# A change to a kernel

A Trainium2 kernel in raw Bass. Each change is traced through the code before it is run; then its result is given, and at the end why.

## The inputs

From the reference program:

~~~python
D_MODEL = 1024
BATCH = 1
SEQ = 128
DEPTH = 2
DEC_BATCH = 1
DEC_SEQ = 512
PAST_LEN = 256
GRID_W = 64
Q_BLOCK = 128
ROPE_THETA = 10000.0
EPS = 1e-6
N_MOD = 6
HEAD_DIM = 64
MIX_W = D_MODEL
MLA_HEADS = 6
MLA_NOPE = 32
MLA_ROPE = 32
MLA_V = 64
KV_RANK = 128
GQA_HEADS = 6
GQA_KV_HEADS = 2
GQA_GROUP = GQA_HEADS // GQA_KV_HEADS
DIFF_HEADS = 4
DIFF_QK = 32
DIFF_V = 64
MLA_W = MLA_HEADS * MLA_V
GQA_W = GQA_HEADS * HEAD_DIM
DIFF_W = DIFF_HEADS * DIFF_V
IN_SIZES = (MLA_HEADS * (MLA_NOPE + MLA_ROPE), KV_RANK, MLA_ROPE,
            GQA_HEADS * HEAD_DIM, GQA_KV_HEADS * HEAD_DIM, GQA_KV_HEADS * HEAD_DIM,
            DIFF_HEADS * 2 * DIFF_QK, DIFF_HEADS * 2 * DIFF_QK, DIFF_HEADS * DIFF_V)
IN_COLS = sum(IN_SIZES)
N_GROUPS = 4
EXPERTS_PER_GROUP = 4
N_EXPERTS = N_GROUPS * EXPERTS_PER_GROUP
TOP_K = 2
D_FF_EXPERT = 256
kernel_name = 'hybrid_diffusion_prefix_trunk_step'
~~~

The reference program's inputs, by name, type and shape:

~~~text
x_prompt: float32 [1, 128, 1024]
x_sample: float32 [1, 512, 1024]
c: float32 [1, 1024]
cache_mla_ckv: float32 [1, 2, 256, 128]
cache_mla_krope: float32 [1, 2, 256, 32]
cache_gqa_k: float32 [1, 2, 256, 2, 64]
cache_gqa_v: float32 [1, 2, 256, 2, 64]
cache_diff_k: float32 [1, 2, 256, 4, 2, 32]
cache_diff_v: float32 [1, 2, 256, 4, 64]
c_ctx: float32 [1024]
norm1_g: float32 [2, 1024]
norm2_g: float32 [2, 1024]
w_mod: float32 [2, 1024, 6144]
b_mod: float32 [2, 6144]
w_in: float32 [2, 1024, 1952]
mla_kv_norm_g: float32 [2, 128]
mla_w_uk: float32 [2, 128, 6, 32]
mla_w_uv: float32 [2, 128, 6, 64]
gqa_q_norm_g: float32 [2, 64]
gqa_k_norm_g: float32 [2, 64]
diff_lambda: float32 [2, 4, 32]
diff_norm_g: float32 [2, 64]
w_out: float32 [2, 1024, 1024]
moe_w_group: float32 [2, 1024, 4]
moe_b_group: float32 [2, 4]
moe_w_router: float32 [2, 1024, 16]
moe_b_router: float32 [2, 16]
moe_w_gate: float32 [2, 16, 1024, 256]
moe_w_up: float32 [2, 16, 1024, 256]
moe_w_down: float32 [2, 16, 256, 1024]
final_norm_g: float32 [1024]
~~~

## The kernel

This version passes the check below. Parts that the changes do not touch are left out, as marked.

~~~python
from contextlib import ExitStack, nullcontext
import numpy as np
import concourse.bass as bass
from concourse import mybir
F32 = mybir.dt.float32
I32 = mybir.dt.int32
ALU = mybir.AluOpType
ACT = mybir.ActivationFunctionType
AX = mybir.AxisListType
P = 128
D = 1024
KC = D // P
DEPTH = 2
T_CTX, T_LAT, PAST = 128, 512, 256
NT = (T_CTX + T_LAT) // P
EPS = 1e-6
GRID_W = 64
ROPE_THETA = 10000.0
RANK = 128
HM, HG, GKV, GJ, HD = 6, 6, 2, 3, 4
FF = 256
# ... lines 22 to 30 stand in the diff
KCOL = [0, 128, 768, 256, 384, 512, 640]
SEEN = [0, 1, 3, 4, 5, 6]
KEYS = NU * P
# ... lines 34 to 48 left out
    return 512 + 128 * (u - 6), 576 + 128 * (u - 6)
WO_COLS = [(0, 384), (384, 768), (768, 1024)]
# ... lines 51 to 66 stand in the diff
SLOT_AT = {u[:3]: u[3] for u in USES}
USE_BEFORE = [max((h for h in range(g) if USES[h][3] == u[3]), default=None) for g, u in enumerate(USES)]
USE_CUM = [16 * sum({"moe": 0, "out": 4}.get(v[0], 1) for v in USES[:g + 1] if v[3] == u[3])
           for g, u in enumerate(USES)]
def trunk(nc, a, o):
# ... lines 72 to 77 left out
    with ctx:
        def sb(name, cols, dt=F32):
            return ctx.enter_context(nc.sbuf_tensor(name, [P, cols], dt))
        def sem(name):
            return ctx.enter_context(nc.semaphore(name))
        x = sb("x", NT * D)
        hT_region = sb("hT_region", KC * NT * P)
        ring = sb("ring", RING * 4096)
        arena = sb("arena", 6 * KEYS + NU * 768 + NT * D)
        qT = sb("qT", 2 * D)
# ... lines 88 to 108 left out
        cond_e = sb("cond_e", KC * 2)
        silu_c = sb("silu_c", KC * 2)
# ... lines 111 to 134 stand in the diff
        slot = [ring[:, s * 4096:(s + 1) * 4096] for s in range(RING)]
        kT = arena[:, 0:6 * KEYS].rearrange("p (j n) -> p j n", j=6)
        V0 = 6 * KEYS
        V = arena[:, V0:V0 + NU * 768].rearrange("p (u n) -> p u n", u=NU)
        Q0 = V0 + NU * 768
# ... lines 140 to 150 stand in the diff
               for s in range(2)]
        y_in = [[v[:, 1024 * k:1024 * (k + 1)] for k in range(2)]
                for v in (hT_region[:, 0:2048], hT_region[:, 2048:4096], arena[:, V0 + 4 * 768:V0 + 4 * 768 + 2048],
                          arena[:, Q0 + D:Q0 + 3 * D], arena[:, Q0 + 3 * D:Q0 + 5 * D])]
# ... lines 155 to 170 left out
        hidT = [work[:, 1024 + 256 * s:1024 + 256 * (s + 1)].rearrange("p (c n) -> p c n", c=2)
# ... lines 172 to 174 left out
        inv9 = small[:, 30:39]
        lam4 = small[:, 86:90]
        lam = small[:, 90:91]
# ... lines 178 to 183 stand in the diff
            if j < MOD_FIRST:
                r = 32 * (j // 2)
# ... lines 186 to 192 left out
        def mod_bank(j):
            return 2 + j % 2 if j < MOD_FIRST else 1 + 2 * (j % 2)
# ... lines 195 to 202 stand in the diff
        s_cond = sem("s_cond")
        s_modbias = sem("s_modbias")
# ... lines 205 to 214 left out
        s_hg = [[sem(f"s_hg{l}_{s}") for s in range(2)] for l in range(DEPTH)]
        s_yout = [[sem(f"s_yout{l}_{s}") for s in range(2)] for l in range(DEPTH)]
        s_yin = [sem(f"s_yin{t}") for t in range(NT)]
        s_fill = sem("s_fill")
# ... lines 219 to 241 left out
        qt_done = sem("qt_done")
# ... lines 243 to 261 left out
        wo_done = sem("wo_done")
# ... lines 263 to 277 left out
        r_rows = sem("r_rows")
        idx_ready = sem("idx_ready")
        experts_ready = sem("experts_ready")
# ... lines 281 to 283 left out
        gu_done = [sem(f"gu_done{l}") for l in range(DEPTH)]
# ... lines 285 to 288 left out
        dn_done = [sem(f"dn_done{l}") for l in range(DEPTH)]
# ... lines 290 to 304 left out
        def key_norm_rows(pool, l, t, rsqrt):
            pool.wait_ge(ss9_ready, l * NT + t + 1)
            rsqrt(rs9, ss9, 9).then_inc(rs9_ready, 1)
            if t == 0:
# ... lines 309 to 311 left out
                for dst, src in (
# ... lines 313 to 318 left out
                    pool.dma_start(dst, src).then_inc(s_ctxout, 16)
        def y_copy_a(act, l, i):
            with if_used(act, i):
                act.wait_ge(dn_done[l], i + 1)
                y_buffer_free(act, l, i)
                act.activation(y_out[i % 2][:, 512:1024], ps[:, 6, :], ACT.Copy).then_inc(y_evac_a[l], 1)
        def y_buffer_free(eng, l, i):
            if i >= 2:
                eng.wait_ge(s_yout[l][i % 2], 16 * (i // 2))
# ... lines 328 to 336 stand in the diff
            RT[0] += n
            return v
        def v3(v, n):
            return v.rearrange("p (t n) -> p t n", n=n)
        def v4(v):
            return v.rearrange("p (t g e) -> p t g e", t=NT, g=NGRP)
        r_gm, r_gs, r_gex, r_gtop = rt(5), rt(20), rt(20), rt(5)
        r_t1, r_t2, r_t3, r_og = rt(20), rt(20), rt(5), rt(20)
# ... lines 345 to 354 stand in the diff
        @block.sync
        def _(sp):
            for k, src in enumerate((a["c_ctx"], a["c"][0])):
                sp.dma_start(cond[:, k * KC:(k + 1) * KC], src.rearrange("(p c) -> p c", c=KC)).then_inc(s_cond, 16)
            def slot_free(g):
                uk, ul, ui, _ = USES[USE_BEFORE[g]]
                if uk == "mod":
                    sp.wait_ge(mod_done, ul * N_MOD + ui + 1)
                elif uk == "in":
                    sp.wait_ge(z_done, ul * 4 * NT + 4 * (NT - 1) + ui + 1)
                    if ui == 3:
# ... lines 366 to 408 stand in the diff
                if kind == "in" and i < 2 and l >= 1:
                    sp.wait_ge(s_yin[i], l * 32)
                if USE_BEFORE[g] is not None:
                    slot_free(g)
                if kind == "out":
                    c0, c1 = WO_COLS[i]
                    wo, dst = a["w_out"][l], to[:, 0:KC * (c1 - c0)].rearrange("p (c n) -> p c n", c=KC)
                    for rows, p0, c_ in ((wo[0:384], 0, 0), (wo[384:576], 0, 3), (wo[576:768], 64, 3),
# ... lines 417 to 419 left out
                        sp.dma_start(dst[p0:p0 + np_, c_:c_ + nc_, :],
                                     rows.rearrange("(c p) n -> p c n", p=np_)[:, :, c0:c1]
                                     ).then_inc(w_landed[at], 16)
                    continue
                name, (c0, c1) = {"mod": ("w_mod", (i * 512, (i + 1) * 512)), "in": ("w_in", BLK[min(i, 3)])}[kind]
                sp.dma_start(to[:, 0:KC * (c1 - c0)].rearrange("p (c n) -> p c n", c=KC),
                             a[name][l].rearrange("(p c) n -> p c n", c=KC)[:, :, c0:c1]
                             ).then_inc(w_landed[at], 16)
        @block.gpsimd
        def _(pool):
            dma = pool.dma_start
            for v in (ident[:], wuk[:], sel64[:], k_tok[:]):
# ... lines 432 to 461 stand in the diff
            pool.memset(sel64[64:128, 1:2], 1.0 / 64)
            pool.drain()
            pool.sem_inc(c_const, 1)
            dma(x_t[0], a["x_prompt"][0]).then_inc(s_x0, 16)
            roots = [0]
            def rsqrt(out, v, n):
                pool.tensor_scalar(v, v, EPS, None, ALU.add).then_inc(eps_in, 1)
# ... lines 469 to 518 left out
            pool.wait_ge(w_landed[0], 32)
# ... lines 520 to 525 stand in the diff
                for k in range(2):
                    dma(mod_rows[l, k], a["b_mod"][l]).then_inc(s_modbias, 16)
            for l in range(DEPTH):
# ... lines 529 to 557 left out
                def rows(dst, j):
                    for k in range(2):
                        dma(dst[:, k, :], row_b(mod_rows[l, k, j * D:(j + 1) * D], D)
                            ).then_inc(s_bcast, 16)
                for t in range(NT - 1):
                    squares(t)
# ... lines 564 to 571 stand in the diff
                dma(gate1l, row_b(mod_rows[l, 1, 2 * D:3 * D], D)).then_inc(s_gate1, 16)
                rows(b2b, 3)
# ... lines 574 to 576 left out
                dma(gate2c, row_b(mod_rows[l, 0, 5 * D:6 * D], D)).then_inc(s_gate2, 16)
                for t in range(NT):
# ... lines 579 to 581 left out
                    dma(h_rows[t * P:(t + 1) * P, :], h2).then_inc(s_hout, 16)
                pool.wait_ge(slots_ready, l + 1)
# ... lines 584 to 595 stand in the diff
                        if i < 2:
                            pool.wait_ge(wo_done, l * 15 + 15)
# ... lines 598 to 602 left out
                        ).then_inc(s_hg[l][i % 2], 16)
                    if i >= 3:
                        y_store(i - 3)
                    if i == 1:
                        if l + 1 < DEPTH:
                            pool.wait_ge(modT_done, 2 * l + 4)
                        dma(gate2l, row_b(mod_rows[l, 1, 5 * D:6 * D], D)).then_inc(s_gate2, 16)
                        if l + 1 == DEPTH:
                            dma(gain_f, row_b(a["final_norm_g"], D)).then_inc(s_final, 16)
                    if 3 <= i < 9 and l + 1 < DEPTH:
# ... lines 613 to 621 stand in the diff
                            out=y_in[t][k], out_offset=None, in_=y_rows,
                            in_offset=bass.IndirectOffsetOnAxis(ap=slots_i[:, k * NT + t:k * NT + t + 1], axis=0)
# ... lines 624 to 628 left out
            def y_leaves(t):
                pool.wait_ge(f_out, t + 1)
                dst = o["y_prompt"][0] if t == 0 else o["y_sample"][0, (t - 1) * P:t * P, :]
# ... lines 632 to 641 left out
        def _(act):
# ... lines 643 to 651 left out
            def norm1_sums(l, t):
# ... lines 653 to 660 left out
                act.activation(xn[t % 2], x_t[t], ACT.Square, scale=D ** -0.5,
                               accum_out=ss1[:, t:t + 1]).then_inc(ss1_ready, 1)
# ... lines 663 to 682 left out
            def final_sums(t):
                act.wait_ge(x_ready, (DEPTH - 1) * NT + t + 1)
                act.activation(work[:, 1024 * (t % 2):1024 * (t % 2 + 1)], x_t[t], ACT.Square, scale=D ** -0.5,
                               accum_out=ssf[:, t:t + 1]).then_inc(f_ss, 1)
                act.drain()
            for l in range(DEPTH):
# ... lines 689 to 735 left out
                def probs(k, m):
# ... lines 737 to 741 left out
                    act.activation(v, v, ACT.Exp, bias=negm[:, 2 * (k % 3) + m:2 * (k % 3) + m + 1], scale=-1.0,
                                   accum_out=sums[:, c:c + 1]).then_inc(exp_done, 1)
                def probsT(k, b):
                    t, p = divmod(k, N_PR)
                    u = UNIT_OF[p]
                    to = prT[u % 2]
# ... lines 748 to 803 left out
                def rows_in(i):
                    with if_used(act, i):
                        act.wait_ge(gt_done[l], i + 1)
                        if i >= 2:
                            act.wait_ge(gu_done[l], i - 1)
                        act.activation(hgT[i % 2][:, 4:8, :], ps[:, 1, :].rearrange("p (c n) -> p c n", c=4),
                                       ACT.Copy).then_inc(gt_evac_a[l], 1)
# ... lines 811 to 844 left out
        def _(dve):
# ... lines 846 to 870 left out
            for l in range(DEPTH):
# ... lines 872 to 1019 left out
                def difference(k):
# ... lines 1021 to 1029 left out
                    to = p1
                    if p in (6, 8):
                        to = dbuf if t else dctx
# ... lines 1033 to 1078 left out
                def x_add(t, b):
                    c0, c1 = WO_COLS[b]
# ... lines 1081 to 1087 stand in the diff
                    tt(x_t[t][:, c0:c1], x_t[t][:, c0:c1], xo_tmp[:, 0:c1 - c0], ALU.add).then_inc(xo_done, 1)
                    dve.drain()
# ... lines 1090 to 1153 left out
                tt(r_d, r_m2, r_m1, ALU.subtract).then_inc(r_sub, 1)
                first_of(v3(r_es2, 4), r_m2, r_o2)
                for O_, o_ in ((r_O1, r_o1), (r_O2, r_o2)):
                    tt(v4(O_), v3(r_og, 4).unsqueeze(3).to_broadcast([P, NT, NGRP, EPG]),
# ... lines 1158 to 1168 stand in the diff
                dve.drain()
# ... lines 1170 to 1199 stand in the diff
                red(r_sl[:, 0:NT], v3(r_O1, NE), AX.X, ALU.add)
                red(r_sl[:, NT:2 * NT], v3(r_O2, NE), AX.X, ALU.add)
# ... lines 1202 to 1208 stand in the diff
                tt(tile_hot, by_tile(r_tl), tiles, ALU.is_ge)
                dve.drain()
                red(r_tl, tile_hot, AX.X, ALU.add)
# ... lines 1212 to 1217 left out
                tt(place_hot, r_sl.unsqueeze(2).to_broadcast([P, 2 * NT, P]),
                   lane[:].unsqueeze(1).to_broadcast([P, 2 * NT, P]), ALU.is_equal)
                tok = tok_id[:].unsqueeze(2).to_broadcast([P, NT, N_ET])
# ... lines 1221 to 1226 stand in the diff
                dve.drain()
                tt(r_den, r_den, r_gtop, ALU.mult)
                dve.drain()
# ... lines 1230 to 1237 stand in the diff
                        if i >= 2:
                            dve.wait_ge(gu_done[l], i - 1)
                        cp(hgT[i % 2][:, 0:4, :], ps[:, 0, :].rearrange("p (c n) -> p c n", c=4)).then_inc(gt_evac_d[l], 1)
# ... lines 1241 to 1253 left out
                def hiddenT(i):
                    with if_used(dve, i):
                        dve.wait_ge(ht_done[l], i + 1)
                        if i >= 2:
                            dve.wait_ge(dn_done[l], i - 1)
                        cp(hidT[i % 2], ps[:, 4, 0:FF].rearrange("p (c n) -> p c n", c=2)).then_inc(ht_evac[l], 1)
                def y_copy(i):
                    with if_used(dve, i):
                        dve.wait_ge(dn_done[l], i + 1)
                        y_buffer_free(dve, l, i)
                        cp(y_out[i % 2][:, 0:512], ps[:, 5, :]).then_inc(y_evac_d[l], 1)
                load_tiles_used(dve, l)
                rows_in(0)
# ... lines 1267 to 1276 stand in the diff
                    add_experts(l, t)
# ... lines 1278 to 1282 left out
        def _(pe):
            mm = pe.matmul
# ... lines 1285 to 1303 left out
            def mod_T(l):
# ... lines 1305 to 1307 left out
                for j in range(2):
                    if j == 1:
                        pe.wait_ge(modT_done, 2 * l + 1)
                    for c in range(KC):
                        at = 2 * (KC * j + c)
# ... lines 1313 to 1342 left out
            for l in range(DEPTH):
                w_slots = {}
                def landed(kind, i):
# ... lines 1346 to 1402 left out
                def scores(k):
                    t, p = divmod(k, N_PR)
                    block_, plane, rows, n, _ = pair_of(p)
# ... lines 1406 to 1582 left out
                last.then_inc(r_rows, 1)
                def rows_T(i):
                    with if_used(pe, i):
                        pe.wait_ge(s_hg[l][i % 2], 16 * (i // 2 + 1))
# ... lines 1587 to 1591 left out
                        for c in range(KC):
# ... lines 1593 to 1611 stand in the diff
                        if i >= 1:
                            pe.wait_ge(ht_evac[l], i)
                        for c in range(2):
                            last = tr(ps[:, 4, c * P:(c + 1) * P], hid[i % 2][:, c:FF:2])
# ... lines 1616 to 1639 stand in the diff
                        down(i - 1)
# ... lines 1641 to 1649 left out
def _rope_table():
# ... lines 1651 to 1654 left out
    row, col = (n // GRID_W).astype(np.float32), (n % GRID_W).astype(np.float32)
# ... lines 1656 to 1668 left out
def kernel(**inputs):
# ... lines 1670 to 1672 left out
    arrays, a, o = {}, {}, {}
# ... lines 1674 to 1679 stand in the diff
    for name, shape in _OUTS:
        o[name] = nc.dram_tensor(f"out_{name}", shape, F32, kind="ExternalOutput").ap()
# ... lines 1682 to 1684 left out
~~~

## The check

Each version is built for the chip and then run in the instruction-level simulator with its race detector on. The run must end, and the outputs must be finite and agree with the reference within bounds. A version can fail by a data race, a semaphore race, a deadlock, NaN or inf, wrong values, a read of memory that it has not written, or a refusal by the build. The simulator fills memory that was never written with NaN and refuses most reads of bytes that still belong to an earlier tile. The race detector takes semaphore waits and drains, with what follows from them, as order. Queue order serves between TensorE's matmuls and transposes, except in the row-tile case below; on another engine it does not order a compute instruction's write after an earlier compute instruction's read, whatever the distance. It also counts as data races, when nothing orders them, two engines on one PSUM bank and 32-partition quadrant, reads included; two matmuls from different row tiles of one tiling mode into one bank and quadrant; and two Pool instructions in which different Q7 cores both read or both write the same 16 partitions, the cores being counted from each operand's start partition. A wait on an engine's compute instruction covers its earlier compute instructions. Most reads of SBUF or PSUM bytes last written under another tensor's name are refused, padding included.

## Change 1, to the kernel above

~~~diff
--- before.py
+++ after.py
@@ -22,9 +22,13 @@
 NE, NGRP, EPG = 16, 4, 4
 BLK = [(0, 512), (512, 928), (928, 1440), (1440, 1952)]
 N_PAIR = 2 * NT * P
-N_ET = (N_PAIR + NE * (P - 1)) // P
+HALF = P // 2
+N_ET = ((N_PAIR + NE * HALF) // HALF - 1 + 1) // 2
+N_HALF = 2 * N_ET
+C_MAX = NT * P // HALF
 N_SLOT = N_ET * P
 MIN_ET = -(-N_PAIR // P)
+EI_SLOT, EI_NEW, EI_A, EI_FORM, EI_USED = N_HALF, 2 * N_HALF, 3 * N_HALF, 3 * N_HALF + N_ET, 4 * N_HALF
 N_SMALL_IN = 20
 N_SMALL_FIRST = 12
 NU = 2 + NT
@@ -51,16 +55,30 @@
 RING = 4
 N_MOD = 12
 MOD_FIRST = 4
+LATE = (3, 2, 0, 1)
+EVEN_SLOTS = (LATE[0], LATE[2])
+def step_tables():
+    at = [LATE[x % RING] for x in range(NE)] + [0]
+    a, form = [], []
+    for x in range(NE):
+        odd, even = (x, x + 1) if x % 2 else (x + 1, x)
+        a += [at[x], at[odd]]
+        form += [2, EVEN_SLOTS.index(LATE[even % RING])]
+    out = np.zeros((2, 2, NE), np.float32)
+    for k, g in enumerate((a, form)):
+        for x in range(NE - 1):
+            out[k, 1, x] = g[2 * x + 1] - g[2 * x]
+            out[k, 0, x] = g[2 * x + 2] - g[2 * x + 1]
+    return out
 def ring_uses():
-    late = (3, 2, 0, 1)
     uses = [("mod", 0, j, j) for j in range(MOD_FIRST)]
     for l in range(DEPTH):
         uses += [("in", l, b, b) for b in range(len(BLK))]
         uses += [("mod", l, j, (j - MOD_FIRST) % 3) for j in range(MOD_FIRST, N_MOD)]
         uses += [("out", l, b, (b + N_MOD - MOD_FIRST) % 3) for b in range(len(WO_COLS))]
         if l + 1 < DEPTH:
-            uses += [("mod", l + 1, j, late[j]) for j in range(MOD_FIRST)]
-        uses += [("moe", l, i, late[i % RING]) for i in range(N_ET)]
+            uses += [("mod", l + 1, j, LATE[j]) for j in range(MOD_FIRST)]
+        uses += [("moe", l, e, LATE[e]) for e in range(RING)]
     return uses
 USES = ring_uses()
 USE_AT = {u[:3]: g for g, u in enumerate(USES)}
@@ -111,24 +129,20 @@
         modrow = sb("modrow", 2 * 512)
         modcol = sb("modcol", 2 * 2 * KC)
         small = sb("small", 160)
-        negh = sb("negh", 16)
         sums = sb("sums", 2 * MAPS)
-        fac = sb("fac", 16)
         rec1 = sb("rec1", 4)
         msv = sb("msv", 4)
         negm = sb("negm", 6)
         coef = sb("coef", 2)
         desc = sb("desc", 4)
-        k128 = sb("k128", NT)
-        le = sb("le", NE * NE)
         lt = sb("lt", NT * NT)
-        iota_t = sb("iota_t", N_ET)
         rout_w = sb("rout_w", 2 * NT)
         tok_id = sb("tok_id", NT)
         lane = sb("lane", P)
+        lane_w = sb("lane_w", 64)
         slots_i = sb("slots_i", 2 * NT, I32)
         idx = sb("idx", N_ET, I32)
-        experts_i = sb("experts_i", N_ET + 1, I32)
+        experts_i = sb("experts_i", EI_USED + 1, I32)
         ps = ctx.enter_context(nc.psum_tensor("ps", [P, 8, 512], F32))
         x_t = [x[:, t * D:(t + 1) * D] for t in range(NT)]
         hT = hT_region[:].rearrange("p (c n) -> p c n", c=KC)
@@ -140,11 +154,11 @@
         q_tok = [arena[:, Q0 + t * D:Q0 + (t + 1) * D] for t in range(NT)]
         gate1c, gate1l = arena[:, 1024:2048], arena[:, 0:1024]
         b2b = arena[:, 2048:4096].rearrange("p (k n) -> p k n", k=2)
-        gate2c = arena[:, 4096:5120]
+        gate2c = qT[:, 0:D]
         gain_f = arena[:, 0:1024]
-        gain_b = q_tok[1]
+        gain_b = q_tok[4]
         a2b = arena[:, Q0 + 2 * D:Q0 + 4 * D].rearrange("p (k n) -> p k n", k=2)
-        w_dn = [arena[:, 9216 + 2048 * s:9216 + 2048 * (s + 1)] for s in range(2)]
+        DN0 = 4096
         y_out = [arena[:, 13312 + 1024 * s:13312 + 1024 * (s + 1)] for s in range(2)]
         hg = [hT_region[:, 1024 * s:1024 * (s + 1)] for s in range(2)]
         hgT = [hT_region[:, 2048 + 1024 * s:2048 + 1024 * (s + 1)].rearrange("p (c n) -> p c n", c=KC)
@@ -178,6 +192,12 @@
         neglam = small[:, 91:92]
         ss2, rs2 = small[:, 104:109], small[:, 109:114]
         ssf, rsf = small[:, 114:119], small[:, 119:124]
+        fac, negh = small[:, 39:55], small[:, 55:71]
+        slot_step = small[:, 124:140]
+        by_step = lane_w[:, 0:64].rearrange("p (k n) -> p k n", k=2)
+        k64 = small[:, 140:150]
+        iota_t = lane[:, 0:N_HALF]
+        two = lane[:, 0:N_HALF:2]
         k_view = [k_tok[:, 640 * s:640 * (s + 1)] for s in range(2)]
         gate2l = modrow[:, 0:D]
         def mod_rows_of(j):
@@ -195,8 +215,10 @@
         mod_c = modcol[:].rearrange("p (j k c) -> p j k c", j=2, k=2)
         silu_v = silu_c[:].rearrange("p (k c) -> p k c", k=2)
         w_landed = [sem(f"w_landed{s}") for s in range(RING)]
+        wgu_first = [sem(f"wgu_first{e}") for e in range(RING)]
+        wd_first = [sem(f"wd_first{e}") for e in range(RING)]
         wgu_landed = [[sem(f"wgu_landed{l}_{s}") for s in range(RING)] for l in range(DEPTH)]
-        wd_landed = [[sem(f"wd_landed{l}_{s}") for s in range(2)] for l in range(DEPTH)]
+        wd_landed = [[sem(f"wd_landed{l}_{s}") for s in range(RING)] for l in range(DEPTH)]
         s_setup_dma = sem("s_setup_dma")
         s_small = sem("s_small")
         s_vcache = sem("s_vcache")
@@ -328,9 +350,13 @@
         tiles_used = {}
         def load_tiles_used(eng, l):
             eng.wait_ge(experts_ready, l + 1)
-            tiles_used[eng] = eng.value_load(experts_i[0:1, N_ET:N_ET + 1], min_val=MIN_ET, max_val=N_ET)
+            tiles_used[eng] = eng.value_load(experts_i[0:1, EI_USED:EI_USED + 1], min_val=MIN_ET, max_val=N_ET)
         def if_used(eng, i):
             return eng.If(tiles_used[eng] > i) if i >= MIN_ET else nullcontext()
+        def else_inc(eng, i, signal, by):
+            if i >= MIN_ET:
+                with eng.Else():
+                    eng.sem_inc(signal, by)
         RT = [0]
         def rt(n, base=work):
             v = base[:, RT[0]:RT[0] + n]
@@ -345,10 +371,13 @@
         r_sel, r_es, r_m1, r_m2, r_o1, r_o2 = rt(80), rt(20), rt(5), rt(5), rt(20), rt(20)
         r_es2, r_d, r_ex2, r_den = rt(20), rt(5), rt(5), rt(5)
         r_O1, r_O2, r_M = rt(80), rt(80), rt(80)
-        r_cn, r_rank, r_big, r_add = rt(80), rt(80), rt(400), rt(80)
+        r_cn, r_rank, r_big, r_add = rt(80), rt(80), rt(N_HALF * NE), rt(80)
         r_c, r_nt, r_incl, r_excl = rt(16), rt(16), rt(16), rt(16)
-        r_sl, r_tl, r_ex = rt(2 * NT), rt(2 * NT), rt(N_ET)
+        r_sl, r_tl, r_ex = rt(2 * NT), rt(2 * NT), rt(N_HALF)
+        r_at, r_one, r_two, r_used = rt(N_HALF), rt(N_HALF), rt(N_ET), rt(1)
+        r_par, r_lim, r_steps, r_le = rt(NE // 2), rt(NE), rt(2 * N_ET), rt(NE * NE)
         assert RT[0] <= 2048
+        r_wide = hT_region[:, 4352:4352 + N_HALF * NE]
         tile_hot = hT_region[:, 2048:2048 + 2 * NT * N_ET].rearrange("p (k i) -> p k i", i=N_ET)
         pair_tok = hT_region[:, 2560:2560 + 2 * NT * N_ET].rearrange("p (k i) -> p k i", i=N_ET)
         place_hot = hT_region[:, 3072:3072 + 2 * NT * P].rearrange("p (k n) -> p k n", n=P)
@@ -366,43 +395,53 @@
                         sp.wait_ge(pv_done, (ul + 1) * NUT)
                 elif uk == "out":
                     sp.wait_ge(wo_done, ul * 15 + 3 * (NT - 1) + ui + 1)
-                elif USES[g][0] == "moe":
-                    sp.wait_ge(gu_done[ul], ui + 1)
                 else:
-                    for tile in range(ui % RING, ui + 1, RING):
-                        if tile >= MIN_ET - RING:
-                            with if_used(sp, tile):
-                                sp.wait_ge(gu_done[ul], tile + 1)
-            def tile_expert(l, i):
-                return sp.snap(l * NE + sp.value_load(experts_i[0:1, i:i + 1], min_val=0, max_val=NE - 1))
-            def down_weights(l, i):
-                with if_used(sp, i):
-                    if i >= 2:
-                        sp.wait_ge(dn_done[l], i - 1)
-                    else:
-                        sp.wait_ge(wo_done, l * 15 + 15)
-                    sp.dma_start(w_dn[i % 2].rearrange("p (c n) -> p c n", c=2),
-                                 a["moe_w_down"].rearrange("l e (p c) n -> (l e) p c n", c=2)[tile_expert(l, i)]
-                                 ).then_inc(wd_landed[l][i % 2], 16)
+                    sp.wait_ge(gu_done[ul], N_ET)
+            def gate_up_weights(l, e, to, landed):
+                dst = to.rearrange("p (c k n) -> p c k n", c=KC, k=2)
+                for k, name in enumerate(("moe_w_gate", "moe_w_up")):
+                    sp.dma_start(dst[:, :, k, :], a[name].rearrange("l e (p c) f -> (l e) p c f", c=KC)[e]
+                                 ).then_inc(landed, 16)
+            def down_weights(l, e, to, landed):
+                sp.dma_start(to.rearrange("p (c n) -> p c n", c=2),
+                             a["moe_w_down"].rearrange("l e (p c) n -> (l e) p c n", c=2)[e]).then_inc(landed, 16)
+            def first_of_expert(u):
+                return sp.If(sp.value_load(experts_i[0:1, EI_NEW + u:EI_NEW + u + 1], min_val=0, max_val=1) > 0)
+            def expert_and_slot(l, u):
+                e = sp.value_load(experts_i[0:1, u:u + 1], min_val=0, max_val=NE - 1)
+                at = sp.value_load(experts_i[0:1, EI_SLOT + u:EI_SLOT + u + 1], min_val=0, max_val=RING - 1)
+                return sp.snap(l * NE + e), at
+            def gate_up_of_step(l, i):
+                sp.wait_ge(gu_done[l], i - 1)
+                for u in (2 * i, 2 * i + 1):
+                    with first_of_expert(u):
+                        e, at = expert_and_slot(l, u)
+                        gate_up_weights(l, e, ring[:, bass.ds(sp.snap(at * 4096), 4096)], wgu_landed[l][u % RING])
+                    with sp.Else():
+                        sp.sem_inc(wgu_landed[l][u % RING], 32)
+            def down_of_step(l, i):
+                sp.wait_ge(dn_done[l], i - 1)
+                for u in (2 * i, 2 * i + 1):
+                    with first_of_expert(u):
+                        e, at = expert_and_slot(l, u)
+                        down_weights(l, e, arena[:, bass.ds(sp.snap(at * 2048 + DN0), 2048)], wd_landed[l][u % RING])
+                    with sp.Else():
+                        sp.sem_inc(wd_landed[l][u % RING], 16)
             for g, (kind, l, i, at) in enumerate(USES):
-                if kind == "moe" and i == 0:
-                    load_tiles_used(sp, l)
-                if kind == "moe" and i == 1:
-                    sp.wait_ge(s_hg[l][0], 16)
                 to = slot[at]
                 if kind == "moe":
-                    with if_used(sp, i):
-                        slot_free(g)
-                        dst = to.rearrange("p (c k n) -> p c k n", c=KC, k=2)
-                        e = tile_expert(l, i)
-                        for k, name in enumerate(("moe_w_gate", "moe_w_up")):
-                            sp.dma_start(dst[:, :, k, :],
-                                         a[name].rearrange("l e (p c) f -> (l e) p c f", c=KC)[e]
-                                         ).then_inc(wgu_landed[l][i % RING], 16)
-                    if i >= 1:
-                        down_weights(l, i - 1)
-                    if i == N_ET - 1:
-                        down_weights(l, i)
+                    slot_free(g)
+                    gate_up_weights(l, l * NE + i, to, wgu_first[i])
+                    if i == 0:
+                        sp.wait_ge(wo_done, l * 15 + 15)
+                    down_weights(l, l * NE + i, arena[:, DN0 + 2048 * at:DN0 + 2048 * (at + 1)], wd_first[i])
+                    if i == RING - 1:
+                        sp.wait_ge(experts_ready, l + 1)
+                        for step in range(2, N_ET + 1):
+                            if step < N_ET:
+                                gate_up_of_step(l, step)
+                            if step > 2:
+                                down_of_step(l, step - 1)
                     continue
                 if kind == "in" and i == 0 and l == 0:
                     sp.wait_ge(w_landed[2], 16)
@@ -432,30 +471,29 @@
                 pool.memset(v, 0.0)
             pool.memset(tri[:], 1.0)
             pool.memset(ones[:], 1.0)
-            pool.memset(le[:], 1.0)
             pool.memset(lt[:], 1.0)
-            pool.memset(negh[:], -0.5)
+            pool.memset(negh, -0.5)
             pool.memset(inv9[:, 0:1], 1.0 / RANK)
             pool.memset(inv9[:, 1:9], 1.0 / 64)
             pool.iota(desc[:], pattern=[[-1, 4]], base=4, channel_multiplier=0,
                       allow_small_or_imprecise_dtypes=True)
-            pool.iota(k128[:], pattern=[[P, NT]], base=0, channel_multiplier=0,
+            pool.iota(k64, pattern=[[HALF, C_MAX]], base=0, channel_multiplier=0,
                       allow_small_or_imprecise_dtypes=True)
-            pool.iota(iota_t[:], pattern=[[1, N_ET]], base=0, channel_multiplier=0,
-                      allow_small_or_imprecise_dtypes=True)
+            for e in range(RING):
+                pool.memset(slot_step[:, e:NE:RING], float(LATE[(e + 1) % RING] - LATE[e]))
             pool.iota(tok_id[:], pattern=[[P, NT]], base=0, channel_multiplier=1,
                       allow_small_or_imprecise_dtypes=True)
             pool.iota(lane[:], pattern=[[1, P]], base=0, channel_multiplier=0,
                       allow_small_or_imprecise_dtypes=True)
             pool.drain()
+            pool.memset(k64[:, 0:1], -1.0)
+            pool.memset(slot_step[:, NE - 1:NE], 0.0)
             pool.affine_select(out=ident[:], in_=ident[:], compare_op=ALU.not_equal, fill=1.0, base=0,
                                pattern=[[-1, P]], channel_multiplier=1)
             pool.affine_select(out=tri[:], in_=tri[:], compare_op=ALU.is_gt, fill=0.0, base=0,
                                pattern=[[1, P]], channel_multiplier=-1)
             pool.affine_select(out=lt[:], in_=lt[:], compare_op=ALU.is_gt, fill=0.0, base=0,
                                pattern=[[1, NT], [-1, NT]], channel_multiplier=0)
-            pool.affine_select(out=le[:], in_=le[:], compare_op=ALU.is_ge, fill=0.0, base=0,
-                               pattern=[[1, NE], [-1, NE]], channel_multiplier=0)
             pool.drain()
             pool.memset(sel64[0:64, 0:1], 1.0 / 64)
             pool.drain()
@@ -520,6 +558,8 @@
             dma(x[:, D:].rearrange("p (t n) -> p t n", t=NT - 1),
                 a["x_sample"][0].rearrange("(t p) n -> p t n", p=P)).then_inc(s_setup_dma, 16)
             norm1_root(0, 1)
+            dma(by_step[0:1, :, :].rearrange("p k n -> p (k n)"),
+                a["step_tables"].rearrange("k m e -> (k m e)").unsqueeze(0)).then_inc(s_fill, 16)
             small_loads(0, N_SMALL_FIRST, N_SMALL_IN)
             value_loads(0)
             for l in range(DEPTH):
@@ -564,8 +604,10 @@
                     factors(t)
                     if t == 2:
                         pool.wait_ge(qt_done, l * 2 * NT + 8)
+                        rows(a2b, 4)
+                    if t == 3:
+                        pool.wait_ge(qt_done, l * 2 * NT + 10)
                         dma(gain_b, row_b(a["norm2_g"][l], D)).then_inc(s_bcast, 16)
-                        rows(a2b, 4)
                 pool.wait_ge(s_done, (l + 1) * NS)
                 pool.wait_ge(s_ctxout, l * 96 + 96)
                 dma(gate1c, row_b(mod_rows[l, 0, 2 * D:3 * D], D)).then_inc(s_gate1, 16)
@@ -584,12 +626,13 @@
                 pool.wait_ge(idx_ready, l + 1)
                 pool.wait_ge(s_hout, l * 80 + 80)
                 if l == 0:
-                    pool.wait_ge(s_fill, 16)
+                    pool.wait_ge(s_fill, 32)
                 def y_store(i):
                     with if_used(pool, i):
                         pool.wait_ge(y_evac_d[l], i + 1)
                         pool.wait_ge(y_evac_a[l], i + 1)
                         dma(y_rows[i * P:(i + 1) * P, :], y_out[i % 2]).then_inc(s_yout[l][i % 2], 16)
+                    else_inc(pool, i, s_yout[l][i % 2], 16)
                 load_tiles_used(pool, l)
                 for i in range(N_ET):
                     with if_used(pool, i):
@@ -613,9 +656,8 @@
                         small_loads(l + 1, N_SMALL_IN * (i - 3) // 6, N_SMALL_IN * (i - 2) // 6)
                 for i in range(N_ET - 3, N_ET):
                     y_store(i)
-                for i in range(MIN_ET - 2, N_ET):
-                    with if_used(pool, i):
-                        pool.wait_ge(s_yout[l][i % 2], 16 * (i // 2 + 1))
+                for k in range(2):
+                    pool.wait_ge(s_yout[l][k], 16 * (N_ET // 2))
                 for t in range(NT):
                     for k in range(2):
                         pool.indirect_dma_start(
@@ -1081,7 +1123,7 @@
                     n = 3 * t + b
                     if n == 0:
                         dve.wait_ge(s_gate1, (l + 1) * 32)
-                        dve.wait_ge(s_fill, 16)
+                        dve.wait_ge(s_fill, 32)
                     dve.wait_ge(wo_done, l * 15 + n + 1)
                     tt(xo_tmp[:, 0:c1 - c0], ps[:, n % 4, 0:c1 - c0], (gate1l if t else gate1c)[:, c0:c1], ALU.mult)
                     dve.drain()
@@ -1158,11 +1200,13 @@
                        v3(o_, 4).unsqueeze(2).to_broadcast([P, NT, NGRP, EPG]), ALU.mult)
                 dve.drain()
                 tt(r_M, r_O1, r_O2, ALU.add).then_inc(r_mask, 1)
+                tt(r_le.rearrange("p (e s) -> p e s", e=NE), lane[:, 0:NE].unsqueeze(2).to_broadcast([P, NE, NE]),
+                   lane[:, 0:NE].unsqueeze(1).to_broadcast([P, NE, NE]), ALU.is_ge)
                 dve.wait_ge(r_count, l + 1)
                 cp(r_cn, ps[:, 6, 128:208])
                 cp(r_rank, ps[:, 6, 256:336])
                 dve.drain()
-                big4 = r_big.rearrange("p (t e s) -> p t e s", t=NT, e=NE)
+                big4 = r_big[:, 0:NT * NE * NT].rearrange("p (t e s) -> p t e s", t=NT, e=NE)
                 tt(big4, r_cn.rearrange("p (s e) -> p e s", e=NE).unsqueeze(1).to_broadcast([P, NT, NE, NT]),
                    v3(lt[:], NT).unsqueeze(2).to_broadcast([P, NT, NE, NT]), ALU.mult)
                 red(r_c, r_cn.rearrange("p (s e) -> p e s", e=NE), AX.X, ALU.add)
@@ -1170,30 +1214,43 @@
                 red(v3(r_add, NE), big4, AX.X, ALU.add)
                 dve.drain()
                 tt(r_rank, r_rank, r_add, ALU.add)
-                b3 = r_big[:, 0:NE * NT].rearrange("p (e s) -> p e s", e=NE)
-                tt(b3, r_c.unsqueeze(2).to_broadcast([P, NE, NT]),
-                   k128[:].unsqueeze(1).to_broadcast([P, NE, NT]), ALU.is_gt)
+                b3 = r_big[:, 0:NE * C_MAX].rearrange("p (e s) -> p e s", e=NE)
+                tt(b3, r_c.unsqueeze(2).to_broadcast([P, NE, C_MAX]),
+                   k64.unsqueeze(1).to_broadcast([P, NE, C_MAX]), ALU.is_gt)
                 dve.drain()
                 red(r_nt, b3, AX.X, ALU.add)
                 dve.drain()
                 b5 = r_big[:, 0:NE * NE].rearrange("p (e s) -> p e s", e=NE)
                 tt(b5, r_nt.unsqueeze(1).to_broadcast([P, NE, NE]),
-                   le[:].rearrange("p (e s) -> p e s", e=NE), ALU.mult)
+                   r_le.rearrange("p (e s) -> p e s", e=NE), ALU.mult)
                 dve.drain()
                 red(r_incl, b5, AX.X, ALU.add)
                 dve.drain()
-                b6 = r_big[0:1, 0:N_ET * NE].rearrange("p (i e) -> p i e", e=NE)
-                tt(b6, r_incl[0:1, :].unsqueeze(1).to_broadcast([1, N_ET, NE]),
-                   iota_t[0:1, :].unsqueeze(2).to_broadcast([1, N_ET, NE]), ALU.is_le)
                 tt(r_excl, r_incl, r_nt, ALU.subtract)
-                dve.drain()
-                red(r_ex[0:1, :], b6, AX.X, ALU.add)
-                stt(v3(r_rank, NE), r_excl.unsqueeze(1).to_broadcast([P, NT, NE]), float(P), v3(r_rank, NE),
-                    ALU.mult, ALU.add)
-                dve.drain()
-                cp(experts_i[0:1, N_ET:N_ET + 1], r_incl[0:1, NE - 1:NE])
-                dve.drain()
-                ts(experts_i[0:1, 0:N_ET], r_ex[0:1, :], float(NE - 1), None, ALU.min).then_inc(experts_ready, 1)
+                ts(r_par, r_incl[:, 0:NE:2], 0.5, None, ALU.mult)
+                dve.drain()
+                halves = lane[:, 0:N_ET + 1]
+                b7 = r_big[:, 0:NE // 2 * (N_ET + 1)].rearrange("p (e s) -> p e s", s=N_ET + 1)
+                tt(b7, r_par.unsqueeze(2).to_broadcast([P, NE // 2, N_ET + 1]),
+                   halves.unsqueeze(1).to_broadcast([P, NE // 2, N_ET + 1]), ALU.is_equal)
+                ts(r_lim[:, 0:NE:2], r_nt[:, 0:NE:2], float(HALF), -float(HALF), ALU.mult, ALU.add)
+                ts(r_lim[:, 1:NE:2], r_nt[:, 1:NE:2], 0.0, float(HALF), ALU.mult, ALU.add)
+                dve.drain()
+                red(r_par, b7, AX.X, ALU.add)
+                tt(v3(r_add, NE), v3(r_rank, NE), r_lim.unsqueeze(1).to_broadcast([P, NT, NE]), ALU.is_ge)
+                dve.drain()
+                ts(r_par, r_par, -float(HALF), float(HALF), ALU.mult, ALU.add)
+                dve.drain()
+                par2 = r_par.unsqueeze(1).unsqueeze(3).to_broadcast([P, NT, NE // 2, 2])
+                a4 = r_add.rearrange("p (t e k) -> p t e k", t=NT, k=2)
+                tt(a4, a4, par2, ALU.mult)
+                ts(r_excl, r_excl, float(HALF), None, ALU.mult)
+                dve.drain()
+                tt(r_excl[:, 1:NE:2], r_excl[:, 1:NE:2], r_par, ALU.subtract)
+                tt(r_rank, r_rank, r_add, ALU.add)
+                dve.drain()
+                tt(v3(r_rank, NE), v3(r_rank, NE), r_excl.unsqueeze(1).to_broadcast([P, NT, NE]), ALU.add)
+                dve.drain()
                 tt(r_O1, r_O1, r_rank, ALU.mult)
                 tt(r_O2, r_O2, r_rank, ALU.mult)
                 dve.drain()
@@ -1202,7 +1259,7 @@
                 dve.drain()
                 def by_tile(v):
                     return v.unsqueeze(2).to_broadcast([P, 2 * NT, N_ET])
-                tiles = iota_t[:].unsqueeze(1).to_broadcast([P, 2 * NT, N_ET])
+                tiles = iota_t[:, 0:N_ET].unsqueeze(1).to_broadcast([P, 2 * NT, N_ET])
                 cp(slots_i[:], r_sl).then_inc(slots_ready, 1)
                 ts(r_tl, r_sl, 1.0 / P, None, ALU.mult)
                 dve.drain()
@@ -1221,6 +1278,37 @@
                 for k in range(2):
                     last = tt(pair_tok[:, k * NT:(k + 1) * NT, :], tile_hot[:, k * NT:(k + 1) * NT, :], tok, ALU.mult)
                 last.then_inc(r_hot, 1)
+                b6 = r_big[0:1, :].rearrange("p (i e) -> p i e", e=NE)
+                row = slice(0, 1)
+                tt(b6, r_incl[row, :].unsqueeze(1).to_broadcast([1, N_HALF, NE]),
+                   iota_t[row, :].unsqueeze(2).to_broadcast([1, N_HALF, NE]), ALU.is_le)
+                ts(r_two[row, :], two[row, :], r_incl[row, NE - 1:NE], None, ALU.is_lt, ALU.add,
+                   accum_out=r_used[row, :])
+                dve.drain()
+                red(r_ex[row, :], b6, AX.X, ALU.add)
+                ts(experts_i[row, EI_USED:EI_USED + 1], r_used[row, :], 0.0, None, ALU.add)
+                b8 = r_big[row, :].rearrange("p (i n) -> p i n", n=2 * NE)
+                b9 = r_wide[row, :].rearrange("p (i n) -> p i n", n=2 * NE)
+                for k in range(2):
+                    dve.drain()
+                    tt(b9, b8, by_step[row, k, :].unsqueeze(1).to_broadcast([1, N_ET, 2 * NE]), ALU.mult)
+                    dve.drain()
+                    red(r_steps[row, k * N_ET:(k + 1) * N_ET], b9, AX.X, ALU.add)
+                dve.drain()
+                tt(b6, b6, slot_step[row, :].unsqueeze(1).to_broadcast([1, N_HALF, NE]), ALU.mult)
+                ts(r_ex[row, :], r_ex[row, :], float(NE - 1), None, ALU.min)
+                dve.drain()
+                red(r_at[row, :], b6, AX.X, ALU.add)
+                tt(r_one[row, 1:N_HALF], r_ex[row, 1:N_HALF], r_ex[row, 0:N_HALF - 1], ALU.subtract)
+                dve.drain()
+                ts(experts_i[row, EI_SLOT:EI_SLOT + N_HALF], r_at[row, :], float(LATE[0]), None, ALU.add)
+                cp(experts_i[row, 0:N_HALF], r_ex[row, :])
+                ts(experts_i[row, EI_A:EI_A + N_ET], r_steps[row, 0:N_ET], float(LATE[0]), None, ALU.add)
+                ts(experts_i[row, EI_FORM:EI_FORM + N_ET], r_steps[row, N_ET:2 * N_ET], 2.0, None, ALU.add)
+                stt(experts_i[row, EI_NEW + 1:EI_NEW + N_HALF], r_ex[row, 1:N_HALF], float(RING), r_one[row, 1:N_HALF],
+                    ALU.is_ge, ALU.mult).then_inc(experts_ready, 1)
+                dve.wait_ge(r_rows, l + 1)
+                cp(idx[:], ps[:, 6, 352:352 + N_ET]).then_inc(idx_ready, 1)
                 dve.wait_ge(r_exp, 2 * l + 2)
                 red(r_gtop, v3(r_gex, 4), AX.X, ALU.add)
                 ts(r_den, r_ex2, 1.0, None, ALU.add)
@@ -1230,8 +1318,6 @@
                 dve.reciprocal(rout_w[:, 0:NT], r_den)
                 dve.drain()
                 tt(rout_w[:, NT:2 * NT], rout_w[:, 0:NT], r_ex2, ALU.mult)
-                dve.wait_ge(r_rows, l + 1)
-                cp(idx[:], ps[:, 6, 352:352 + N_ET]).then_inc(idx_ready, 1)
                 def rows_in(i):
                     with if_used(dve, i):
                         dve.wait_ge(gt_done[l], i + 1)
@@ -1267,10 +1353,10 @@
                 for i in range(N_ET + 1):
                     if i >= 1:
                         hiddenT(i - 1)
+                    if i + 1 < N_ET:
+                        rows_in(i + 1)
                     if i < N_ET:
                         hidden(i)
-                    if i + 1 < N_ET:
-                        rows_in(i + 1)
                     if i >= 1:
                         y_copy(i - 1)
                 for t in range(2 if l + 1 < DEPTH else NT):
@@ -1593,19 +1679,40 @@
                             last = tr(ps[:, c // 4, (c % 4) * P:(c % 4 + 1) * P], hg[i % 2][:, c:D:KC])
                         last.then_inc(gt_done[l], 1)
                 def gate_up(i):
+                    form[i] = pe.value_load(experts_i[0:1, EI_FORM + i:EI_FORM + i + 1], min_val=0, max_val=2)
+                    a_at[i] = pe.value_load(experts_i[0:1, EI_A + i:EI_A + i + 1], min_val=0, max_val=RING - 1)
                     with if_used(pe, i):
-                        pe.wait_ge(wgu_landed[l][i % RING], 32 * (i // RING + 1))
-                        w = slot[SLOT_AT["moe", l, i]].rearrange("p (c n) -> p c n", c=KC)
+                        for u in (2 * i, 2 * i + 1):
+                            if u < RING:
+                                pe.wait_ge(wgu_first[u], 32 * (l + 1))
+                            else:
+                                pe.wait_ge(wgu_landed[l][u % RING], 32 * (u // RING))
                         pe.wait_ge(gt_evac_d[l], i + 1)
                         pe.wait_ge(gt_evac_a[l], i + 1)
                         if i >= 2:
                             pe.wait_ge(hid_ready[l], i - 1)
                         elif l + 1 < DEPTH:
                             pe.wait_ge(mod_evac, (l + 1) * N_MOD + MOD_FIRST)
-                        for c in range(KC):
-                            last = mm(ps[:, 2 + i % 2, :], hgT[i % 2][:, c, :], w[:, c, :],
-                                      start=(c == 0), stop=(c == KC - 1))
-                        last.then_inc(gu_done[l], 1)
+                        wa = ring[:, bass.ds(pe.snap(a_at[i] * 4096), 4096)].rearrange("p (c n) -> p c n", c=KC)
+                        g = ps[:, 2 + i % 2, :]
+                        h = hgT[i % 2]
+                        def of_two(b):
+                            wb = slot[b].rearrange("p (c n) -> p c n", c=KC)
+                            for c in range(KC):
+                                mm(g[0:HALF, :], h[:, c, 0:HALF], wa[:, c, :], start=(c == 0), stop=(c == KC - 1))
+                                last = mm(g[HALF:P, :], h[:, c, HALF:P], wb[:, c, :],
+                                          start=(c == 0), stop=(c == KC - 1))
+                            last.then_inc(gu_done[l], 1)
+                        with pe.If(form[i] > 1):
+                            for c in range(KC):
+                                last = mm(g, h[:, c, :], wa[:, c, :], start=(c == 0), stop=(c == KC - 1))
+                            last.then_inc(gu_done[l], 1)
+                        with pe.Else():
+                            with pe.If(form[i] > 0):
+                                of_two(EVEN_SLOTS[1])
+                            with pe.Else():
+                                of_two(EVEN_SLOTS[0])
+                    else_inc(pe, i, gu_done[l], 1)
                 def hidden_T(i):
                     with if_used(pe, i):
                         pe.wait_ge(hid_ready[l], i + 1)
@@ -1616,24 +1723,47 @@
                         last.then_inc(ht_done[l], 1)
                 def down(i):
                     with if_used(pe, i):
-                        pe.wait_ge(wd_landed[l][i % 2], 16 * (i // 2 + 1))
+                        for u in (2 * i, 2 * i + 1):
+                            if u < RING:
+                                pe.wait_ge(wd_first[u], 16 * (l + 1))
+                            else:
+                                pe.wait_ge(wd_landed[l][u % RING], 16 * (u // RING))
                         pe.wait_ge(ht_evac[l], i + 1)
                         if i >= 1:
                             pe.wait_ge(y_evac_d[l], i)
                             pe.wait_ge(y_evac_a[l], i)
-                        w = w_dn[i % 2].rearrange("p (c n) -> p c n", c=2)
-                        for k in range(2):
-                            for c in range(2):
-                                last = mm(ps[:, 5 + k, :], hidT[i % 2][:, c, :], w[:, c, k * 512:(k + 1) * 512],
-                                          start=(c == 0), stop=(c == 1))
-                        last.then_inc(dn_done[l], 1)
+                        wa = arena[:, bass.ds(pe.snap(a_at[i] * 2048 + DN0), 2048)].rearrange("p (c n) -> p c n", c=2)
+                        h = hidT[i % 2]
+                        def of_two(b):
+                            wb = arena[:, DN0 + 2048 * b:DN0 + 2048 * (b + 1)].rearrange("p (c n) -> p c n", c=2)
+                            for k in range(2):
+                                y = ps[:, 5 + k, :]
+                                for c in range(2):
+                                    cols = slice(k * 512, (k + 1) * 512)
+                                    mm(y[0:HALF, :], h[:, c, 0:HALF], wa[:, c, cols], start=(c == 0), stop=(c == 1))
+                                    last = mm(y[HALF:P, :], h[:, c, HALF:P], wb[:, c, cols],
+                                              start=(c == 0), stop=(c == 1))
+                            last.then_inc(dn_done[l], 1)
+                        with pe.If(form[i] > 1):
+                            for k in range(2):
+                                for c in range(2):
+                                    last = mm(ps[:, 5 + k, :], h[:, c, :], wa[:, c, k * 512:(k + 1) * 512],
+                                              start=(c == 0), stop=(c == 1))
+                            last.then_inc(dn_done[l], 1)
+                        with pe.Else():
+                            with pe.If(form[i] > 0):
+                                of_two(EVEN_SLOTS[1])
+                            with pe.Else():
+                                of_two(EVEN_SLOTS[0])
+                    else_inc(pe, i, dn_done[l], 1)
                 load_tiles_used(pe, l)
+                form, a_at = {}, {}
                 rows_T(0)
                 for i in range(N_ET + 1):
+                    if i < N_ET:
+                        gate_up(i)
                     if i >= 1:
                         hidden_T(i - 1)
-                    if i < N_ET:
-                        gate_up(i)
                     if i + 1 < N_ET:
                         rows_T(i + 1)
                     if i >= 1:
@@ -1674,6 +1804,7 @@
     given = {name: np.ascontiguousarray(inputs[name]) for name in _INS}
     given["rope_table"] = _rope_table()
     given["layer_consts"] = _layer_consts()
+    given["step_tables"] = step_tables()
     for name, v in given.items():
         arrays[f"in_{name}"] = v
         a[name] = nc.dram_tensor(f"in_{name}", v.shape, mybir.dt.from_np(v.dtype), kind="ExternalInput").ap()
~~~

### Trace

1. Hunks in order.
- Constants: HALF=64; N_ET = ((1280+1024)//64)//2 = 18; N_HALF=36, C_MAX=10. experts_i offsets: EI_SLOT 36, EI_NEW 72, EI_A 108, EI_FORM 126, EI_USED 144.
- step_tables, LATE; the ring holds only four "moe" uses per layer.
- Tensors: negh, fac, k128, le, iota_t go; lane_w comes; experts_i becomes 145 columns.
- Arena views: gate2c to qT, gain_b to q_tok[4], DN0=4096. New small/lane views.
- Semaphores wgu_first, wd_first; wd_landed by four.
- else_inc; routing scratch; r_wide.
- SP: preloads of experts 0..3, then loads per step.
- Pool: constants, table DMA (s_fill 32), gain_b order, y_store Else.
- DVE: half-tile routing, moved idx copy, rows_in before hidden.
- PE: dynamic wa, half matmuls, gate_up before hidden_T.
- kernel: step_tables input.

2. Does 18 tiles hold every case? `k64[:, 0:1]` becomes -1, so thresholds are -1, 64, ..., 576. Counts 0 and 64 give 1 half, 65 gives 2, 640 gives 10. The sum is at most 1280/64 + 16 = 36 halves. It fits.

3. Are rows placed where PE expects them? PE puts wa on rows 0:64 and wb on 64:128. The table takes the odd expert as A. If even x ends at odd incl, r_par turns 0.5*incl into 64 (0 for even incl). Then x's ranks >= 64*nt-64 gain 64, x+1 starts 64 earlier, and its ranks >= 64 gain 64 back. Example nt0=1, nt1=2: expert 0 occupies rows 64..127, expert 1 rows 0..63 then 128..191. A = LATE[1] = 2, form = EVEN_SLOTS.index(3) = 0, wb = slot 3 (expert 0). Agrees. An odd x ending at odd incl needs no swap, since it already holds the first half.

4. Does the table sum give those codes? For (x, x) both halves' indicators give g[2x]-g[0]; for (x, x+1) the second adds g[2x+1]-g[2x]. Beyond the used halves all 16 indicators are one, column 15 is zero, and the result is g[30]: form 2, slot LATE[3]. The unconditional `pe.value_load` stays within 0..2 and 0..3. slot_step telescopes likewise, with column 15 zeroed.

5. DVE hazards: each dependent pair has `dve.drain()` between. b7 is written after red(r_incl, b5) drains; r_par is rewritten after b7 drains; the b9 loop drains before each tt and red; b6 is scaled in place only after both products. EI_NEW+0 is never written, but SP reads from u=4. The single experts_ready sits on the last instruction.

6. Scratch: printed rt calls sum to 115+150+35+240+816+64+56+91+316 = 1883, under the asserted 2048. r_wide is 4352..4928 of hT_region (5120), directly after place_hot (3072+1280). by_step row 0 comes from the DMA under lane_w; the s_fill waits become 32 on DVE and Pool.

7. Weight slot reuse: can expert e overwrite e-4 while it is read? Each expert has at least one half, so e-4 ends at half u-4 or earlier. With u=2i+1 that is 2i-3, tile i-2. `sp.wait_ge(gu_done[l], i - 1)` covers tiles 0..i-2. The same arithmetic with dn_done covers down weights. Swaps stay inside a tile.

8. Landing: u<4 waits wgu_first[u]; half u's expert is at most u. At u=4 the wait is 32, at u=8 it is 64, at u=35 it is 256. Increments for u=8 (step 4) follow gu_done>=3, after tile 2 waited for u=4, so two loads never share an unwaited semaphore. SP's Else adds 32 (gate/up) or 16 (down), matching the DMAs. Down steps 2..17 are all issued, as step runs to 18.

9. Could SP and PE block each other? Step 3: gate_up needs gu_done>=2, down_of_step(2) needs dn_done>=1. PE reaches down(0) in iteration 1, and needs down_of_step(2) only in iteration 3. Middle, step 9: gu_done>=8, then dn_done>=7 for step 8; PE's down(8) comes in iteration 9 after gate_up(9), loaded just before. Last: gu_done counts 18 through else_inc, freeing the next layer's slots. On DVE, rows_in(i+1) needs gu_done>=i and rows_T(i+1), which needs only hidden(i-1). No cycle; ACT's loop is left out.

10. PSUM: g[0:64] and g[64:128] share a bank but not a quadrant. The Trainium skill clears has_written per bank and written quadrants, so the interleaved start flags do not disturb each other. Both are column tiles of full K=128, so no row tiles meet.

11. Arena: down weights occupy 4096..12288, over kT's tail, V, q_tok[0] and half of q_tok[1]. SP waits wo_done 15, which needs x_add to have freed banks, hence s_gate1, hence Pool's s_ctxout wait. y_out at 13312..15360 lies above. gain_b at 14848..15872 waits qt_done 10, the last transpose of q_tok[4]. gate2c on qT follows Pool's s_done wait. y_in[2] (8448..10496) is gathered after all y stores, hence after the down matmuls.

12. else_inc on dn_done: with n used tiles, down(n-1) carries an increment, and iteration n+1 runs `eng.sem_inc(signal, by)` for down(n) with no wait between. Could y_copy(n-1), waiting dn_done>=n, be met by the second increment? The Trainium skill's PSUM page warns that a sequencer-only increment can pass a running matmul, so on silicon this is doubtful. Under the check, queue order serves between TensorE instructions and a wait on an engine's compute instruction covers its earlier compute instructions, so the later increment follows the matmul. Whether sem_inc counts as such is not printed. gu_done has no such doubt: down(n-2) waits ht_evac, whose transposes follow gate_up(n-1).

13. Pool's `else_inc(pool, i, s_yout[l][i % 2], 16)`: a DMA may be in flight, but used tiles' waits have passed once y_evac was seen. The only remaining wait is 16*9=144, which needs all nine. No ambiguity.

14. Weighing: indices, slots, counts and overlaps agree. The one open place is the undrained dn_done increment in step 12, which would be a semaphore race if the detector separates it from the matmul. The riskiest new access is the dynamic ring write, closed by `sp.wait_ge(gu_done[l], i - 1)`. The forecast is a pass, with C as the chief alternative.

Verdict before the run: it passes the check (chance of passing: 64 in 100).

### Result

The version failed with a semaphore race.

~~~text
SemaphoreRace: SP (I-3017) waits for semaphore $240 dn_done0 >= 15, which can be met by PE (I-20774) (incremented it to 15) and also by PE (I-21209) (incremented it to 16): on hardware the wait may pass after either.
~~~

## Trying a fix

Step 12 found this fault. SP's wait is `dn_done0 >= 15` in `down_of_step(0, 16)`; I-20774 belongs to `down(14)`, I-21209 likely to `down(15)`'s Else. A repair must order each Else increment after earlier ones; a wait there does so, also for `gu_done`.

~~~diff
--- before.py
+++ after.py
@@ -354,7 +354,9 @@
         def if_used(eng, i):
             return eng.If(tiles_used[eng] > i) if i >= MIN_ET else nullcontext()
-        def else_inc(eng, i, signal, by):
+        def else_inc(eng, i, signal, by, after=None):
             if i >= MIN_ET:
                 with eng.Else():
+                    if after is not None:
+                        eng.wait_ge(signal, after)
                     eng.sem_inc(signal, by)
         RT = [0]
@@ -1713,5 +1715,5 @@
                             with pe.Else():
                                 of_two(EVEN_SLOTS[0])
-                    else_inc(pe, i, gu_done[l], 1)
+                    else_inc(pe, i, gu_done[l], 1, i)
                 def hidden_T(i):
                     with if_used(pe, i):
@@ -1756,5 +1758,5 @@
                             with pe.Else():
                                 of_two(EVEN_SLOTS[0])
-                    else_inc(pe, i, dn_done[l], 1)
+                    else_inc(pe, i, dn_done[l], 1, i)
                 load_tiles_used(pe, l)
                 form, a_at = {}, {}
~~~

Before tile i each semaphore has received exactly i increments, one per tile, so the new wait can be met and orders increment i+1 after those that SP counts. The awaited instructions were all issued earlier by PE itself, so no cycle arises. Pool's Else needs no wait: only its final wait for 144 remains, and it counts all increments. The main risk is a second fault hidden behind this one, for example in a left-out part or in the dynamic accesses. Chance of passing: 73 in 100.

The patched version stopped with an error in the simulator.

~~~text
RuntimeError: Attempt to update semaphore #149 s_yout0_1 but it's being used by a software dma
~~~

### A second try, on top of the first

The first fault is gone: no race on dn_done0 is reported, and another fault that it hid now shows. The message says that an update of s_yout0_1 was refused because a software DMA uses that semaphore. `y_store` issues `dma(y_rows[...], y_out[i % 2])` from Pool, whose completion adds 16 to `s_yout[l][i % 2]`. Change 1 added `else_inc(pool, i, s_yout[l][i % 2], 16)`, so Pool itself also adds 16 for an unused tile. With tile 14 the last used, the first such tile is 15, which is odd: s_yout0_1. Pool's own `sem_inc` may not raise it, so the final wait for 16 * 9 = 144 cannot stand either. The repair needs the final waits to count used tiles only, as before. The Else increments of SP are on semaphores of its own DMAs, and the message names none of them.

~~~diff
--- before.py
+++ after.py
@@ -635,5 +635,4 @@
                         pool.wait_ge(y_evac_a[l], i + 1)
                         dma(y_rows[i * P:(i + 1) * P, :], y_out[i % 2]).then_inc(s_yout[l][i % 2], 16)
-                    else_inc(pool, i, s_yout[l][i % 2], 16)
                 load_tiles_used(pool, l)
                 for i in range(N_ET):
@@ -659,6 +658,7 @@
                 for i in range(N_ET - 3, N_ET):
                     y_store(i)
-                for k in range(2):
-                    pool.wait_ge(s_yout[l][k], 16 * (N_ET // 2))
+                for i in range(MIN_ET - 2, N_ET):
+                    with if_used(pool, i):
+                        pool.wait_ge(s_yout[l][i % 2], 16 * (i // 2 + 1))
                 for t in range(NT):
                     for k in range(2):
~~~

Tiles 8 and 9 are always used, so waits for 80 on both semaphores cover every earlier store, and each later used tile adds its own wait. A later store on one semaphore follows `y_evac_d` and `y_evac_a`, whose copies waited for the store two tiles before, so no wait is ambiguous. Unused tiles raise nothing and are never awaited. What remains is the risk of a further hidden fault in the gathers or in layer 1. Chance of passing: 80 in 100.

The patched version passed the check.

The run confirms that both faults are gone under the check; the patched version was not run on a chip. The patch cures them. It gives up Pool's Else increments and the unconditional final wait. The wait before the Else on `gu_done` was not tested alone and adds order that step 12 already found. The first try said "Pool's Else needs no wait". That holds for order, but the simulator refused that Else's update itself. It also said that a repair "must order each Else increment after earlier ones". That is too strict: an increment that a wait for at least a count did not count is also safe when it is ordered after that wait.

## Why change 1 failed

The deciding rule is on the Trainium skill's PSUM page: semaphore operations run on the sequencer, which waits only for dispatch, so a bare increment is no completion signal for a matmul still in flight. Before the change `last.then_inc(dn_done[l], 1)` was the printed increment, and unused tiles raised nothing.

A chip could be harmed. `y_copy(14)` waits `dve.wait_ge(dn_done[l], i + 1)` and could read bank 5 while a matmul of `down(14)` writes it; ACT has the same wait for bank 6. The page calls that a collision with wrong data (not run). SP's own early pass is milder: unused halves load nothing.

The second rule is the simulator's, by its message: an engine may not update a semaphore that a software DMA is using. Stores issued from Pool are software DMAs. Before the change only they raised `s_yout` in the printed lines, and the final waits stood under `if_used`.

The trace in hindsight. Step 12 reached the right pair, `down(n-1)`'s matmul and the next Else on `dn_done`, and even the page's warning. It then leaned towards safety: queue order between TensorE instructions, and "a wait on an engine's compute instruction covers its earlier compute instructions".

Neither applies. Queue order concerns TensorE accesses, while `eng.sem_inc` is a sequencer operation. The second rule needs a wait on the matmul, and none stands between the two increments.

It also tested only `y_copy`; SP's `sp.wait_ge(dn_done[l], i - 1)`, which step 7 covers only as "the same arithmetic with dn_done", takes the same value when its `i` is 16. Step 14 then ranked a pass above the one place it had found open.

Step 13 asked only whether a wait on `s_yout` could be ambiguous. It did not ask whether Pool may itself raise a semaphore that its software DMAs increment, and the second run stopped there.

The contrast in step 12 for `gu_done` holds: `pe.wait_ge(ht_evac[l], i + 1)` in `down(n-2)` orders `gate_up(n-1)` before the next Else. The patched version waits there as well.

To carry over. When a bare `sem_inc`, in a skipped branch or elsewhere, raises a semaphore that matmuls also increment, look for order that puts it after the completions that a wait counts, or after the wait itself. PE program order does not keep the two counts apart. Where software DMAs raise the semaphore, leave it to them and do not let a wait count on an engine's update; making the waits conditional is one way.
